# A change to a kernel

A Trainium2 kernel in raw Bass. Each change is traced through the code before it is run; then its result is given, and at the end why.

## The inputs

From the reference program:

~~~python
D_MODEL = 2048
BATCH = 1
SEQ = 256
DEPTH = 1
HEAD_DIM = 128
HA = 8
HA_KV = 2
H_IDX = 16
D_IDX = 64
TOPK_MAX = 256
HB = 8
ROPE_THETA = 500000.0
ROT_A = HEAD_DIM // 4
ROT_IDX = D_IDX // 4
Q_BLOCK = 128
D_FF = -(-8 * D_MODEL // (3 * 256)) * 256
D_PLE = 256
EPS = 1e-6
NEG_INF = float('-inf')
SPLIT_SIZES = (
    HA * HEAD_DIM,
    HA_KV * HEAD_DIM,
    HA_KV * HEAD_DIM,
    H_IDX * D_IDX,
    D_IDX,
    H_IDX,
    HB * HEAD_DIM,
    HB * HEAD_DIM,
    HB * HEAD_DIM,
    HB,
    D_MODEL,
    D_MODEL,
)
N_IN = sum(SPLIT_SIZES)
kernel_name = 'hybrid_dsa_fox_gated_block'
_drawn_inputs = setup_inputs
def setup_inputs(seed: int = 0) -> dict:
    key = jax.random.key(seed)
    ks = jax.random.split(key, 17)
    f32 = jnp.float32
    def normal(k, shape, fan_in):
        return jax.random.normal(k, shape, f32) * fan_in ** -0.5
    def gain(k, shape):
        return 1.0 + 0.05 * jax.random.normal(k, shape, f32)
    wa = HA * HEAD_DIM
    wb = HB * HEAD_DIM
    return {
        'x': jax.random.normal(ks[0], (BATCH, SEQ, D_MODEL), f32),
        'p': jax.random.normal(ks[1], (DEPTH, BATCH, SEQ, D_PLE), f32),
        'positions': jnp.broadcast_to(jnp.arange(SEQ, dtype=jnp.int32), (BATCH, SEQ)),
        'g_mix': gain(ks[2], (DEPTH, D_MODEL)),
        'w_in': normal(ks[3], (DEPTH, D_MODEL, N_IN), D_MODEL),
        'b_f': 1.0 + 0.5 * jax.random.normal(ks[4], (DEPTH, HB), f32),
        'w_o_a': normal(ks[5], (DEPTH, wa, D_MODEL), wa),
        'w_o_b': normal(ks[6], (DEPTH, wb, D_MODEL), wb),
        'w_out': normal(ks[7], (DEPTH, D_MODEL, D_MODEL), D_MODEL),
        'g_ffn': gain(ks[8], (DEPTH, D_MODEL)),
        'w_ffn_gate': normal(ks[9], (DEPTH, D_MODEL, D_FF), D_MODEL),
        'w_ffn_up': normal(ks[10], (DEPTH, D_MODEL, D_FF), D_MODEL),
        'w_ffn_down': normal(ks[11], (DEPTH, D_FF, D_MODEL), D_FF),
        'g_ple': gain(ks[12], (DEPTH, D_MODEL)),
        'w_ple_gate': normal(ks[13], (DEPTH, D_MODEL, D_MODEL), D_MODEL),
        'w_ple_proj': normal(ks[14], (DEPTH, D_PLE, D_MODEL), D_PLE),
        'g_final': gain(ks[15], (D_MODEL,)),
    }
def setup_inputs(seed=0):
    import zlib
    import numpy as np
    out = dict(_drawn_inputs(seed))
    spreads = {}
    factors = {'g_ple': 7.262}
    for name, (base, spread) in spreads.items():
        noise = np.random.default_rng([zlib.crc32(name.encode()), seed]).standard_normal(out[name].shape)
        drawn = base * np.exp(spread * noise) if base else spread * noise
        out[name] = jnp.asarray(drawn.astype(out[name].dtype))
    for name, factor in factors.items():
        out[name] = (out[name] * factor).astype(out[name].dtype)
    return out
~~~

## The kernel

This version passes the check below. Parts that the changes do not touch are left out, as marked.

~~~python
import concourse.bass as bass
from concourse import mybir
F32 = mybir.dt.float32
F32R = mybir.dt.float32r
I32 = mybir.dt.int32
ALU = mybir.AluOpType
ACT = mybir.ActivationFunctionType
AX_X = mybir.AxisListType.X
ds = bass.ds
P = 128
D_MODEL, TOK, D_FF, D_PLE = 2048, 256, 5632, 256
HA, HA_KV, H_IDX, D_IDX, HB, HEAD = 8, 2, 16, 64, 8, 128
# ... lines 13 to 22 left out
WIDE = 512
KW = 2
CHUNK = KC * GROUP
# ... lines 26 to 61 left out
PLE_CH = K_CH + 1
W_SLOTS, H_SLOTS = 12, 6
HALVES = (5, N_FFN - 5)
HALF = HALVES[0]
LAST_UNITS = (HALF - 1, N_FFN - 1)
GROUPS = 3
# ... lines 68 to 77 stand in the diff
I_DOWN_1 = I_REST + MIXED * HALVES[1]
I_PLE = I_DOWN_1 + 2 * STRIPS[1]
I_END = I_PLE + PLE_CH * N_WIDE
def unit_at(u):
    if u == 0:
        return 0
# ... lines 84 to 88 left out
def groups_of_strips(half):
    return [strips_at(half, m) + at for m in range(2) for at in DOWN_AT[half]]
# ... lines 91 to 118 left out
class Count:
# ... lines 120 to 125 left out
    def enter(self, i, steps, first=0):
        self.fixed -= first * steps
        self.start, self.steps, self.moving = self.fixed, steps, i * steps
    def leave(self, end):
        assert self.fixed - self.start == self.steps, self.fixed - self.start
        self.fixed, self.moving = self.start + end * self.steps, 0
def hybrid_layer(nc, c_rows, x, p, positions, g_mix, w_in, b_f, w_o_a, w_o_b, w_out, g_ffn, w_ffn_gate,
# ... lines 133 to 142 left out
    def sb(name, kb, shape, dt=F32):
        return nc.alloc_sbuf_tensor_at(name, [P, *shape], dt, offset=base + int(kb * 1024))
    x_tok = sb("x_tok", 0, [2, D_MODEL])
    heads_o = sb("heads_o", 16, [KT, 2 * TOK], F32R)
    xg = sb("xg", 16, [2, KT, TOK], F32R)
    junk = sb("junk", 16, [2, D_MODEL])
    hn = sb("hn", 48, [KT, 2 * TOK], F32R)
    mixed = sb("mixed", 48, [2, KT, TOK], F32R)
    ff = sb("ff", 48, [2, 4 * HALVES[1], TOK], F32R)
    x_sum = sb("x_sum", 84, [GROUPS, 2, 2, P])
# ... lines 153 to 158 stand in the diff
    h_ring = sb("h_ring", 112, [H_SLOTS, CHUNK], F32R)
    w_ring = sb("w_ring", 136, [W_SLOTS, CHUNK])
    l_ring = sb("l_ring", 136, [W_SLOTS, CHUNK], F32R)
    gates = sb("gates", 80, [2, 2, D_MODEL])
    q_idx = sb("q_idx", 80, [KT_O, TOK])
    rope = sb("rope", 104, [4, 2 * TOK])
# ... lines 165 to 229 left out
    acc = nc.alloc_psum_tensor("acc", [P, 4, 512], F32)
    side = nc.alloc_psum_tensor("side", [P, 4, 512], F32)
# ... lines 232 to 243 left out
    S = nc.alloc_semaphore
# ... lines 245 to 252 left out
    h_split, l_split, chunk_used = S("h_split"), S("l_split"), S("chunk_used")
# ... lines 254 to 276 left out
    t_sum, s_summed, xs_high, xs_ready = map(S, ("t_sum", "s_summed", "xs_high", "xs_ready"))
    d_first, d_step, d_free = S("d_first"), S("d_step"), S("d_free")
# ... lines 279 to 289 left out
    def _(sp):
        for n in range(N_WIDE):
            cols = slice(WIDE * n, WIDE * (n + 1))
            sp.dma_start(x_tok[:, :, cols], x_rows[:, :, cols]).then_inc(x_loaded[n], 16)
# ... lines 294 to 296 left out
        def load(j, src, n=CHUNK):
            parts = src.shape[1]
            sp.dma_start(ws[:, j, 0:n].rearrange("p (t n) -> p t n", t=parts), src).then_inc(w_loaded[j], 16)
# ... lines 300 to 332 left out
        for at, (n, c) in enumerate(OUT_ORDER):
# ... lines 334 to 337 left out
        def load_piece(i, src):
# ... lines 339 to 345 left out
            sp.dma_start(w_ring[:, j, :].rearrange("p (t n) -> p t n", t=src.shape[1]), src).then_inc(ring_loaded[j], 16)
# ... lines 347 to 370 left out
        def load_down(i, half, n, c):
            k = 4 * HALF * half + KW * c
            load_piece(i, wdown_t[:, k:k + KW, WIDE * n:WIDE * (n + 1)])
        def load_strips(half, m):
            i, n, groups = strips_at(half, m), 2 * m, DOWN_GROUPS[half]
            for e in range(5):
                load_down(i + e, half, n, groups + e)
            load_down(i + 5, half, n + 1 - half, (groups, groups + 5)[half])
            load_down(i + 6, half, n, 0)
            if half == 1 and m == 1:
                move_quads(sp, T_PLE, 0)
            load_down(i + 7, half, n + 1, 0)
            load_down(i + 10, half, n, groups + 5 + half)
            load_down(i + 11, half, n, groups + 6 + half)
            load_down(i + 12, half, n, 1)
            load_down(i + 13, half, n + 1, 1)
            if m == 0:
# ... lines 388 to 402 stand in the diff
            load_gate(c - 2, 0, c)
        load_up(4, 0, 2)
        load_up(5, 0, 3)
        load_gate(6, 0, 0)
        load_up(7, 0, 0)
        load_up(10, 0, 4)
# ... lines 409 to 425 left out
        for at, (n, c) in enumerate(PLE_ORDER):
# ... lines 427 to 443 left out
    def _(pool):
# ... lines 445 to 459 left out
        for at in (0, CAT - P):
# ... lines 461 to 467 left out
        for k, t in enumerate((turn, turn_1)):
            chain.step(pool.tensor_scalar(t[:, :, :], ang[:, :, :], 1.0 / two_pi, (0.25, 0.0)[k], ALU.mult, ALU.add))
            chain.step(pool.tensor_scalar(t[:, :, :], t[:, :, :], rounder, None, ALU.add))
            pool.tensor_scalar(t[:, :, :], t[:, :, :], rounder, None, ALU.subtract).then_inc(turns_ready, 1)
        pool.wait_ge(rope_done, 4)
        for e in range(STEPS_IDX):
            pool.wait_ge(dots_done, FREE + e)
            chain.step(pool.tensor_copy(qi_h[:, :], q_idx[:, e, :]))
            pool.tensor_tensor(qi_l[:, :], q_idx[:, e, :], qi_h[:, :].bitcast(F32), ALU.subtract).then_inc(staged, 1)
# ... lines 477 to 491 left out
    def _(act):
        chain = Count(act, act_step)
        def split_high(u, j):
            act.wait_ge(w_loaded[j], 16 * u)
            act.wait_ge(chunk_used, 4 * (u - 1) + j + 1)
            act.activation(hs[:, j, :], ws[:, j, :], ACT.Copy).then_inc(h_split, 1)
        def split_small(j):
            act.wait_ge(small_loaded[j], 2 * 16)
            act.activation(hs[:, j, 0:SMALL], ws_small[:, j, :], ACT.Copy).then_inc(h_split, 1)
        def take_lo(u_done, g, pair, scale=1.0, bank=acc, dst=None, when=None):
            act.wait_ge(chunk_used, 4 * (u_done + 1) if when is None else when)
            dst = lo[:, pair, :] if dst is None else dst
            act.activation(dst.rearrange("p (m n) -> p m n", m=2), bank[:, 2 * pair:2 * pair + 2, TOK:2 * TOK],
                           ACT.Copy, scale=scale).then_inc(lo_ready, 1)
# ... lines 506 to 512 left out
        act.activation(gains[:, 0:KT], side[:, 0, 0:KT], ACT.Copy).then_inc(gain_ready, 1)
# ... lines 514 to 522 left out
        def x_square(b):
            for n in range(N_WIDE):
                act.wait_ge(x_loaded[n], 16)
            act.activation(junk[:, b, :], x_tok[:, b, :], ACT.Square, accum_out=r_tok[:, b:b + 1]).then_inc(x_squares, 1)
# ... lines 527 to 537 left out
        act.activation(r_row[:, :], side[:, 1, 0:TOK], ACT.Copy).then_inc(r_row_ready, 1)
        act.wait_ge(chunk_used, SLOTS)
        act.activation(lo[:, 0, 0:TOK], acc[:, 0, TOK:2 * TOK], ACT.Copy).then_inc(lo_ready, 1)
# ... lines 541 to 548 left out
        act.activation(gains[:, KT:3 * KT], side[:, 0, KT:3 * KT], ACT.Copy).then_inc(more_ready, 1)
# ... lines 550 to 601 left out
        def head_units(u0, head0, pair0):
            with act.Fori(0, 2) as i:
                for e in range(4):
# ... lines 605 to 614 left out
                    act.activation(pt[:, :], side[:, 2, 0:CAT], ACT.Copy).then_inc(pt_ready, 1)
# ... lines 616 to 620 left out
                    act.activation(heads_o[:, ds(tile, 1), 0:TOK], side[:, 3, 0:TOK], ACT.Copy).then_inc(o_high, 1)
# ... lines 622 to 636 left out
        def mixed_high(n):
            act.wait_ge(moved, 16 * MOVES * (T_MIX + n + 1))
            act.activation(in_quads(mixed[:, 0, 4 * n:4 * n + 4, :]), by_tile(t_cols), ACT.Copy).then_inc(mix_high, 1)
# ... lines 640 to 651 left out
        def squares(stage, n):
            act.wait_ge(x_new, 4 * stage + n + 1)
            if stage + n > 0:
                act.wait_ge(x_sq, 8 * stage + 2 * n)
            for b in range(2):
                act.activation(sq[:, b, :], x_tok[:, b, WIDE * n:WIDE * (n + 1)], ACT.Square,
                               accum_out=parts_sq[:, stage, b, n:n + 1]).then_inc(x_sq, 1)
# ... lines 659 to 667 left out
        def piece_high(i):
            j = i % W_SLOTS
            act.wait_ge(ring_loaded[j], 16 * LOADS[i])
            if i >= H_SLOTS:
                act.wait_ge(chunk_used, C_FFN - H_SLOTS + i + 1)
            act.activation(h_ring[:, i % H_SLOTS, :], w_ring[:, j, :], ACT.Copy).then_inc(h_split, 1)
        def piece_highs(first, n):
            for i in range(first, first + n):
                piece_high(i)
        def upper_high(i):
            j, upper = i % W_SLOTS, slice(WIDE, CHUNK)
            act.wait_ge(ring_loaded[j], 16 * LOADS[i])
            act.wait_ge(chunk_used, C_FFN - H_SLOTS + i + 1)
            act.activation(h_ring[:, i % H_SLOTS, upper], w_ring[:, j, upper], ACT.Copy).then_inc(h_split, 1)
        def sums_high(i, sums):
            act.wait_ge(t_sum, sums)
            act.wait_ge(chunk_used, C_FFN - H_SLOTS + i + 1)
            act.activation(h_ring[:, i % H_SLOTS, :], w_ring[:, i % W_SLOTS, :], ACT.Copy).then_inc(h_split, 1)
# ... lines 686 to 691 left out
        for n in range(N_WIDE):
            split_and_move(C_OUT + 8 * n + 4, T_MIX + N_WIDE - 1 + n)
            if n == 0:
                mixed_high(N_WIDE - 1)
                act.wait_ge(p_t, 1)
                act.activation(p_cols[:, :, 0:TOK], side[:, 2, :].rearrange("p (m n) -> p m n", m=2), ACT.Copy).then_inc(p_high, 1)
# ... lines 698 to 704 left out
        def ff_hi(u):
            act.wait_ge(moved, (u + T_FF + 1) * (16 * MOVES))
            t = 4 * (u if u < HALF else u - HALF)
            act.activation(in_quads(ff[:, 0, t:t + 4, :]), by_tile(t_cols), ACT.Copy).then_inc(ff_high, 1)
        def first_highs():
            piece_highs(4, 2)
            act.wait_ge(s_summed, 1)
            act.activation(xs[:, 0, :, :, :], x_sum[:, :, :, :, :], ACT.Copy).then_inc(xs_high, 1)
# ... lines 713 to 722 left out
        def ff_unit(u):
# ... lines 724 to 728 left out
            else:
                summed_high(i + BLOCKS_AT[0])
                piece_highs(i + 8, 2)
                raw_high(i + BLOCKS_AT[1])
                summed_high(i + BLOCKS_AT[1])
                piece_highs(i + 14, 2)
# ... lines 735 to 738 left out
                piece_highs(i + 20, 2)
            piece_high(s)
# ... lines 741 to 743 left out
            act.activation(e_g[:, 0, :], side[:, 0, :], ACT.Copy).then_inc(e_first, 1)
            piece_highs(s + 1, 3)
            act.wait_ge(gate_sum, u + 1)
            for b in range(2):
                ins = act.activation(e_g[:, 2 * b, :], e_g[:, 2 * b, :], ACT.Silu, scale=rms[:, 0, 1, b:b + 1])
            ins.then_inc(ff_silu, 1)
            if last:
                piece_highs(s + 4, 2)
# ... lines 752 to 755 left out
        def strips(half, m):
            i, n = strips_at(half, m), 2 * m
            end = i + STRIPS[half]
            up = end - UP_FROM[half]
            if m == 0:
                act.wait_ge(s_summed, 2 + half)
                dst = (xd_high[:, :, :, :, :], xs[:, 0, :, :, :, :])[half]
                act.activation(dst, d_sum[:, 0:2 + half, :, :, :], ACT.Copy).then_inc(xs_high, 1)
            raw_high(i + DOWN_AT[half][0])
            if m == 0:
                move_quads(act, T_FF + LAST_UNITS[half], 1)
            summed_high(i + DOWN_AT[half][0])
            piece_high(i + 10)
            if m == 0:
                ff_hi(LAST_UNITS[half])
            piece_high(i + 11)
# ... lines 772 to 782 stand in the diff
            piece_highs(up, H_SLOTS)
            act.wait_ge(chunk_used, C_FFN + up)
            if m == 0:
                act.wait_ge(xs_ready, XS_OF[half])
            else:
                act.wait_ge((x_half, x_new)[half], (1, 5)[half])
# ... lines 789 to 802 stand in the diff
                piece_highs(strips_at(0, 1) + 4, 2)
        raw_high(I_REST + BLOCKS_AT[0])
        for u in range(HALF, N_FFN):
            ff_unit(u)
        for m in range(2):
            strips(1, m)
            if m == 0:
                piece_highs(strips_at(1, 1) + 4, 2)
        def ple_gate(n, b):
            act.activation(sig[:, b, :], acc[:, 2 * ((n + 1) % 2) + b, :], ACT.Sigmoid, scale=rms[:, 1, 1, b:b + 1]).then_inc(ple_sig, 1)
        for n in range(N_WIDE):
            i = I_PLE + PLE_CH * n
            if n == 1:
                piece_highs(i + 6, 2)
            elif n > 1:
                piece_highs(i + 4, 4)
            else:
                piece_high(i + 4)
                squares(1, 3)
                act.dma_start(g_out[:, :], g_final.partition_broadcast(P)).then_inc(g_out_loaded, 16)
                piece_highs(i + 5, 2)
                root(1)
                piece_highs(i + 7, 2)
                new_high(1, 3)
                piece_highs(i + 9, 6)
                act.wait_ge(rms_ready, 2)
            if n > 0:
                squares(2, n - 1)
                piece_highs(i + 8, min(5, I_END - i - 8))
# ... lines 832 to 839 left out
        def last_root(b, squares):
            act.wait_ge(x_sq, squares)
# ... lines 842 to 847 left out
        act.activation(sq[:, 0, :], x_tok[:, 0, WIDE * n:], ACT.Square, accum_out=parts_sq[:, 2, 0, n:n + 1]).then_inc(x_sq, 1)
# ... lines 849 to 855 left out
        for n in range(2):
            cols = slice(WIDE * n, WIDE * (n + 1))
            act.activation(out_tok[:, 1, cols], out_tok[:, 1, cols], ACT.Copy, scale=rms[:, 2, 1, 1:2]).then_inc(y_ready_1, 1)
# ... lines 859 to 861 left out
    def _(dve):
        chain = Count(dve, dve_step)
        def split_low(u, j):
            dve.wait_ge(h_split, 4 * u + j + 1)
            dve.tensor_tensor(ls[:, j, :], ws[:, j, :], hs[:, j, :].bitcast(F32), ALU.subtract).then_inc(l_split, 1)
        def split_small(j):
            dve.wait_ge(h_split, j + 1)
            dve.tensor_tensor(ls[:, j, 0:SMALL], ws_small[:, j, :], hs[:, j, 0:SMALL].bitcast(F32), ALU.subtract).then_inc(l_split, 1)
# ... lines 870 to 890 left out
        for t in range(KT // 2):
            dve.wait_ge(hn_high, 2 * t + 2)
            for m in range(2):
                k = 2 * t + m
                dve.scalar_tensor_tensor(hn[:, k, TOK:2 * TOK], x_bank(t)[:, m * TOK:(m + 1) * TOK], gains[:, k:k + 1],
                                         hn[:, k, 0:TOK].bitcast(F32), ALU.mult, ALU.subtract).then_inc(hn_ready, 1)
# ... lines 897 to 917 left out
        dve.tensor_scalar(f_w[F_ROWS, 0, :], s_a[F_ROWS, 0:TOK], bias_f[F_ROWS, 0:1], None, ALU.add).then_inc(f_z, 1)
# ... lines 919 to 934 left out
        for m in range(2):
            dve.tensor_tensor(kib[D_IDX * m:D_IDX * (m + 1), m * TOK:(m + 1) * TOK], s_b[k_rows, 0:TOK],
                              s_b[k_rows, TOK:2 * TOK], ALU.add).then_inc(small_s, 1)
        def split_keys():
            dve.tensor_copy(kib_h[:, :], kib[:, :]).then_inc(small_s, 1)
            dve.wait_ge(small_s, 3)
            dve.tensor_tensor(kib_l[:, :], kib[:, :], kib_h[:, :].bitcast(F32), ALU.subtract).then_inc(small_s, 1)
        def forget_exp():
            dve.wait_ge(f_e, 1)
            dve.tensor_scalar(f_w[F_ROWS, 3, :], f_w[F_ROWS, 2, :], 1.0, None, ALU.add).then_inc(f_l, 1)
        def forget_sums():
# ... lines 946 to 948 left out
            dve.tensor_tensor_scan(c_sum[F_ROWS, :], f_w[F_ROWS, 3, :], f_w[F_ROWS, 2, :], 0.0, ALU.mult, ALU.add).then_inc(f_c, 1)
# ... lines 950 to 955 left out
        def rotate(dst, t, table, swap, mask_rows):
# ... lines 957 to 960 left out
            dve.tensor_tensor(dst[rows], two(t[rows, :]), two(s_b[rows, :]), ALU.add).then_inc(rope_done, 1)
# ... lines 962 to 981 left out
        def indexer_units(u0, dst, scale, step0):
            with dve.Fori(0, 2) as i:
                chain.enter(i, 8)
                for e in range(2):
# ... lines 986 to 989 left out
                    pair, tiles = (u0 + e) % 2, dst[:, ds((e + i * 2) * 2, 2), :]
# ... lines 991 to 993 left out
                    dve.tensor_tensor(tiles, tiles, each_two(r_row), ALU.mult).then_inc(combined, 1)
# ... lines 995 to 1029 left out
        def head_units(u0, head0, per_pass):
            forget = head0 == 0
            with dve.Fori(0, 2) as i:
                chain.enter(i, per_pass)
                for e in range(4):
# ... lines 1035 to 1056 left out
                    dve.tensor_tensor(heads_o[:, ds(tile, 1), TOK:2 * TOK], side[:, 3:4, 0:TOK],
                                      heads_o[:, ds(tile, 1), 0:TOK].bitcast(F32), ALU.subtract).then_inc(o_ready, 1)
# ... lines 1059 to 1097 left out
        def mixed_low(n):
            dve.wait_ge(mix_high, n + 1)
            dve.tensor_tensor(in_quads(mixed[:, 1, 4 * n:4 * n + 4, :]), by_tile(t_cols),
                              in_quads(mixed[:, 0, 4 * n:4 * n + 4, :].bitcast(F32)), ALU.subtract).then_inc(mix_ready, 1)
        for n in range(N_WIDE):
# ... lines 1103 to 1116 left out
            dve.tensor_tensor(mix_b[:, :, :], mix_b[:, :, :], mix_a[:, :, :], ALU.add).then_inc(mix_s, 1)
# ... lines 1118 to 1128 left out
        def new_x(stage, n, pair):
            cols = slice(WIDE * n, WIDE * (n + 1))
            dve.tensor_tensor(x_tok[:, :, cols], acc[:, 2 * pair:2 * pair + 2, :], x_tok[:, :, cols], ALU.add).then_inc(x_new, 1)
            dve.wait_ge(x_new, 4 * stage + n + 1)
            turn_quads(x_tok, WIDE * n)
        def row_sums(stage):
            dve.wait_ge(x_sq, 8 * (stage + 1))
            dve.tensor_reduce(sum_sq[:, stage, :], parts_sq[:, stage, :, :], AX_X, ALU.add).then_inc(sq_sum, 1)
# ... lines 1137 to 1139 left out
        def piece_low(i):
            j = i % W_SLOTS
            dve.wait_ge(h_split, C_FFN + i + 1)
            dve.tensor_tensor(l_ring[:, j, :], w_ring[:, j, :], h_ring[:, i % H_SLOTS, :].bitcast(F32),
                              ALU.subtract).then_inc(l_split, 1)
        def piece_lows(first, n):
            for i in range(first, first + n):
                piece_low(i)
        def upper_low(i):
            j, upper = i % W_SLOTS, slice(WIDE, CHUNK)
            dve.wait_ge(h_split, C_FFN + i + 1)
            dve.tensor_tensor(l_ring[:, j, upper], w_ring[:, j, upper], h_ring[:, i % H_SLOTS, upper].bitcast(F32),
                              ALU.subtract).then_inc(l_split, 1)
        def halves(t):
            return t.rearrange("p (m n) -> p m n", m=2)
        def sums_1_3(i):
# ... lines 1156 to 1160 left out
            dve.tensor_tensor(halves(w_ring[:, t, :]), by_block[:, 0:4:3, :], by_block[:, 2:3, :].broadcast_to([P, 2, WIDE]),
                              ALU.subtract).then_inc(t_sum, 1)
        def sum_2(i):
            dve.wait_ge(chunk_used, C_FFN - W_SLOTS + i + 4)
            dve.wait_ge(t_sum, SUMS_BEFORE[i] + 1)
            dve.tensor_tensor(w_ring[:, (i + 3) % W_SLOTS, 0:WIDE], w_ring[:, (i + 1) % W_SLOTS, WIDE:CHUNK],
                              w_ring[:, (i + 2) % W_SLOTS, 0:WIDE], ALU.add).then_inc(t_sum, 1)
        def sum_4(i):
            t = (i + 3) % W_SLOTS
            dve.wait_ge(t_sum, SUMS_BEFORE[i] + 2)
            dve.tensor_tensor(w_ring[:, t, WIDE:CHUNK], w_ring[:, i % W_SLOTS, WIDE:CHUNK], w_ring[:, t, 0:WIDE],
                              ALU.subtract).then_inc(t_sum, 1)
        def raw_low(i):
            dve.wait_ge(t_sum, SUMS_BEFORE[i] + 3)
            piece_low(i)
# ... lines 1176 to 1183 stand in the diff
            chain.step(dve.tensor_tensor(t[:, :, 0, 1, :], t[:, :, 0, 0, :], t[:, :, 0, 1, :], ALU.subtract))
        def block_sums_1_3(t):
            chain.step(dve.tensor_tensor(t[:, :, 0, 0, :], t[:, :, 1, 1, :], t[:, :, 0, 0, :], ALU.subtract))
            dve.tensor_tensor(t[:, :, 1, 0, :], t[:, :, 1, 0, :], t[:, :, 0, 0, :], ALU.subtract).then_inc(s_summed, 1)
        for n in range(N_WIDE):
            if n < N_WIDE - 1:
                split_chunks(C_OUT + 8 * n + 4, 4)
            else:
                split_chunks(C_OUT + 8 * n + 4, 2)
                sum_parts(x_sum[:, :, :, :, :], xg, GROUPS)
                block_sums_0_2(x_sum[:, :, :, :, :])
                block_sums_1_3(x_sum[:, :, :, :, :])
                split_chunks(C_OUT + 8 * n + 6, 2)
            if n == 0:
                mixed_low(N_WIDE - 1)
                dve.wait_ge(p_high, 1)
                dve.tensor_tensor(p_cols[:, :, TOK:2 * TOK], two(side[:, 2, :]), p_cols[:, :, 0:TOK].bitcast(F32),
                                  ALU.subtract).then_inc(p_ready, 1)
# ... lines 1202 to 1205 left out
            else:
                piece_lows(0, 4)
            dve.wait_ge(chunk_used, C_OUT + OUT_DONE[n])
            new_x(0, n, (n + 1) % 2)
        def ff_low(u):
            dve.wait_ge(ff_high, u + 1)
            t = 4 * (u if u < HALF else u - HALF)
            dve.tensor_tensor(in_quads(ff[:, 1, t:t + 4, :]), by_tile(t_cols),
                              in_quads(ff[:, 0, t:t + 4, :].bitcast(F32)), ALU.subtract).then_inc(ff_ready, 1)
        def up_sums(u):
            dve.wait_ge(chunk_used, C_FFN + unit_end(u))
            dve.tensor_tensor(e_u[:, :, :], e_u[:, :, :], acc[:, 0:2, :], ALU.add).then_inc(up_sum, 1)
        def up_product(u):
            dve.wait_ge(up_sum, u + 1)
            dve.wait_ge(ff_silu, u + 1)
            for b in range(2):
                ins = dve.scalar_tensor_tensor(e_u[:, b, :], e_u[:, b, :], rms[:, 0, 1, b:b + 1], e_g[:, 2 * b, :],
                                               ALU.mult, ALU.mult)
            ins.then_inc(ff_s, 1)
        def first_lows():
# ... lines 1226 to 1230 left out
            dve.wait_ge(xs_high, 1)
            dve.tensor_tensor(xs[:, 1, :, :, :], x_sum[:, :, :, :, :], xs[:, 0, :, :, :].bitcast(F32), ALU.subtract).then_inc(xs_ready, 1)
# ... lines 1233 to 1247 left out
        def ff_unit(u):
# ... lines 1249 to 1277 left out
            steps = 2 * u
            dve.tensor_tensor(e_g[:, 1, :], e_g[:, 0, :], side[:, 1, :], ALU.add).then_inc(e_step, 1)
            dve.wait_ge(e_step, steps + 1)
            dve.tensor_tensor(e_g[:, 2, :], e_g[:, 1, :], side[:, 2, :], ALU.add).then_inc(e_step, 1)
            dve.wait_ge(e_step, steps + 2)
            dve.tensor_tensor(e_u[:, :, :], e_g[:, 1:3, :], side[:, 3:4, :].broadcast_to([P, 2, WIDE]),
                              ALU.subtract).then_inc(e_ready, 1)
            dve.wait_ge(e_ready, u + 1)
            dve.tensor_tensor(e_g[:, 0:3:2, :], e_g[:, 0:3:2, :], acc[:, 2:4, :], ALU.add).then_inc(gate_sum, 1)
            piece_lows(s + 1, 2)
            up_sums(u)
            if last:
                piece_low(s + 3)
                up_product(u)
            else:
                sums_1_3(s + BLOCKS_AT[0])
                piece_low(s + 3)
# ... lines 1295 to 1302 left out
            if u == LAST_UNITS[half] - 2 - half:
                if half == 1:
                    dve.wait_ge(xs_ready, 3)
                dve.wait_ge(ff_ready, u)
                sum_parts(d, ff, GROUPS)
            elif u == LAST_UNITS[half] - 1 - half:
                block_sums_0_2(d)
            elif u == LAST_UNITS[1] - 1:
                block_sums_1_3(d)
        for u in range(HALF):
            ff_unit(u)
        def strips(half, m):
            i, n = strips_at(half, m), 2 * m
            end = i + STRIPS[half]
            up = end - UP_FROM[half]
            evicted = (x_half, x_new)[half]
            lower, upper = (slice(WIDE * (n + e), WIDE * (n + e + 1)) for e in range(2))
            steps = 4 * (2 * half + m)
            if m == 0:
                piece_lows(i + 4, 2)
            first = i + DOWN_AT[half][0]
            sums_1_3(first)
            sum_2(first)
            if m == 0:
                dve.wait_ge(xs_high, XS_OF[half])
                high = (xd_high[:, :, :, :, :], xs[:, 0, :, :, :, :])[half]
                low = (xd_low[:, :, :, :, :], xs[:, 1, :, :, :, :])[half]
                dve.tensor_tensor(low, d_sum[:, 0:2 + half, :, :, :], high.bitcast(F32), ALU.subtract).then_inc(xs_ready, 1)
            sum_4(first)
            raw_low(first)
# ... lines 1333 to 1348 stand in the diff
            if half == 1 and m == 1:
                new_low(1, 1)
# ... lines 1351 to 1377 stand in the diff
            if half == 1:
                dve.wait_ge(x_new, 4 + n + 2)
                turn_quads(x_tok, WIDE * (n + 1))
        for m in range(2):
            strips(0, m)
            if m == 0:
                piece_lows(strips_at(0, 1) + 4, 2)
# ... lines 1385 to 1391 left out
        for m in range(2):
            strips(1, m)
            if m == 0:
                piece_lows(strips_at(1, 1) + 4, 2)
        dve.wait_ge(x_new, 8)
        for n in range(N_WIDE):
# ... lines 1398 to 1400 left out
            if n == 0:
                row_sums(1)
                piece_lows(i + 4, 3)
                inverse(1)
                piece_lows(i + 7, 2)
                new_low(1, 3)
                piece_lows(i + 9, 6)
            elif n == 1:
                piece_lows(i + 6, 2)
            else:
                piece_lows(i + 4, 4)
            if n > 0:
                piece_lows(i + 8, min(5, I_END - i - 8))
            if n < N_WIDE - 1:
# ... lines 1415 to 1417 left out
                dve.tensor_tensor(x_tok[:, :, cols], ple[:, :, :], x_tok[:, :, cols], ALU.add).then_inc(x_new, 1)
# ... lines 1419 to 1421 left out
                for b in range(2):
                    dve.tensor_tensor(out_tok[:, b, cols], x_tok[:, b, cols], g_out[:, cols], ALU.mult).then_inc(y_scaled, 1)
# ... lines 1424 to 1427 left out
        dve.tensor_scalar(so_far[:, :], sum_sq[:, 2, :], 1.0 / D_MODEL, EPS, ALU.mult, ALU.add).then_inc(sq_sum, 1)
        def last_residual(b):
# ... lines 1430 to 1432 left out
            dve.tensor_tensor(x_tok[:, b, cols], ple[:, b, :], x_tok[:, b, cols], ALU.add).then_inc(x_new, 1)
# ... lines 1434 to 1439 left out
        dve.tensor_tensor(out_tok[:, 0, cols], x_tok[:, 0, cols], g_out[:, cols], ALU.mult).then_inc(y_scaled, 1)
        last_inverse(0)
        dve.wait_ge(y_scaled, 2 * N_WIDE - 1)
        for half in range(2):
# ... lines 1444 to 1449 left out
        dve.scalar_tensor_tensor(out_tok[:, 1, cols], x_tok[:, 1, cols], rms[:, 2, 1, 1:2], g_out[:, cols], ALU.mult, ALU.mult).then_inc(y_ready_0, 1)
# ... lines 1451 to 1453 left out
    def _(pe):
        def bank_free(g):
            pe.wait_ge(combined, g - 1)
        def consume(u, j, bank, banks, tiles, src, first, last, width=GROUP):
# ... lines 1458 to 1485 left out
        def unit(u, g, src, pair, between=None, needs=None):
# ... lines 1487 to 1556 left out
        def by_token(at, slot, tiles, src, banks, first, last, width=WIDE):
# ... lines 1558 to 1669 left out
        for at, (n, c) in enumerate(OUT_ORDER):
# ... lines 1671 to 1684 left out
        gate_banks, up_banks = pair_of(acc, 1), pair_of(acc, 0)
        whole, going, second = (True, True), (False, False), (False, True)
        def tiles_of_chunk(c):
            return range(KW * c, KW * (c + 1))
        def product(bank, x, i, half, start, stop):
            at = slice(WIDE * half, WIDE * (half + 1))
            w_h, w_l = h_ring[:, i % H_SLOTS, at], l_ring[:, i % W_SLOTS, at]
# ... lines 1692 to 1696 left out
        def seven_products(i, block, sums, first, last, closes=False, up_free=None):
# ... lines 1698 to 1707 left out
        def block_products(u, g):
            def block(q, b):
                return [xg[:, part, KW * g + q, b * P:(b + 1) * P] for part in range(2)]
            def sums(q, b):
                return [xs[:, part, g, q, b, :] for part in range(2)]
            if g == 0 and u == 0:
                pe.wait_ge(p_ready, 1)
                pe.wait_ge(xs_ready, 1)
            elif g == 0 and u == HALF:
                pe.wait_ge(d_free, 2)
            elif g == 0:
# ... lines 1719 to 1723 left out
                seven_products(unit_at(u) + BLOCKS_AT[g], block, sums, g == 0, g == GROUPS - 1, closes=g == GROUPS - 1, up_free=up_free)
        def strip_products(half, m, g):
            def block(q, b):
                return [ff[:, part, KW * g + q, b * P:(b + 1) * P] for part in range(2)]
            def sums(q, b):
                if half == 0 and g == 2:
# ... lines 1730 to 1742 stand in the diff
            if half == 0:
                seven_products(at, block, sums, g == 0, last, closes=last)
            else:
                seven_products(at, block, sums, g == 0, last, closes=last, up_free=(up_sum, done) if m == 0 else (x_new, 6))
        def ff_unit(u):
            i = unit_at(u)
# ... lines 1749 to 1752 left out
            for c in range(3, 7):
                piece_by_token(i + c - 3, tiles_of_chunk(c), xg, gate_banks, whole if c == 3 else going, False)
            block_products(u, 0)
            piece_by_token(i + 8, tiles_of_chunk(7), xg, gate_banks, going, False)
            piece_by_token(i + 9, tiles_of_chunk(3), xg, up_banks, second, False)
            block_products(u, 1)
            piece_by_token(i + 14, tiles_of_chunk(4), xg, up_banks, going, False)
            piece_by_token(i + 15, tiles_of_chunk(5), xg, up_banks, going, False)
            block_products(u, 2)
            piece_by_token(i + 20, tiles_of_chunk(6), xg, up_banks, going, False)
            piece_by_token(i + 21, tiles_of_chunk(7), xg, up_banks, going, True)
        def gate_chunk(i, c, first=False, last=False):
            piece_by_token(i, tiles_of_chunk(c), xg, gate_banks, whole if first else going, last)
        def up_chunk(i, c, first=False, last=False):
            piece_by_token(i, tiles_of_chunk(c), xg, up_banks, whole if first else going, last)
        pe.wait_ge(x_new, 3)
        pe.wait_ge(xg_ready, 12)
        gate_chunk(0, 2, first=True)
# ... lines 1771 to 1773 left out
        up_chunk(4, 2, first=True)
# ... lines 1775 to 1786 left out
        def down_chunk(i, half, m, c, banks, first, last):
            if m == 0:
                pe.wait_ge(ff_ready, HALF * half + (KW * c + 1) // 4 + 1)
            piece_by_token(i, tiles_of_chunk(c), ff, banks, first, last)
        def strips(half, m):
            i, groups = strips_at(half, m), DOWN_GROUPS[half]
            end = i + STRIPS[half]
# ... lines 1794 to 1797 left out
            for e in range(5):
                down_chunk(i + e, half, m, groups + e, gate_banks, whole if e == 0 else going, False)
            if half == 0:
                pe.wait_ge(*((up_sum, HALF) if m == 0 else (x_half, 2)))
                down_chunk(i + 5, half, m, groups, up_banks, whole, False)
            else:
                down_chunk(i + 5, half, m, groups + 5, gate_banks, going, False)
            strip_products(half, m, 0)
            down_chunk(i + 10, half, m, groups + 5 + half, gate_banks, going, False)
            down_chunk(i + 11, half, m, groups + 6 + half, gate_banks, going, False)
            strip_products(half, m, 1)
# ... lines 1809 to 1817 stand in the diff
        for m in range(2):
            strips(0, m)
        for u in range(HALF, N_FFN):
            ff_unit(u)
        for m in range(2):
            strips(1, m)
        for at, (n, c) in enumerate(PLE_ORDER[0:len(PLE_ORDER) - CLOSING]):
            i, pair = I_PLE + at, (n + 1) % 2
            if c == 0:
                if n < 2:
                    pe.wait_ge(x_new, 7 + n)
                else:
                    pe.wait_ge(ple_out, n - 1)
                if n == 0:
                    pe.wait_ge(p_ready, 1)
                piece_by_token(i, range(KT_PLE), p_cols, pair_of(side, pair), whole, True)
            else:
                if n == 0:
                    pe.wait_ge(xg_ready, KT + KW * c)
                piece_by_token(i, tiles_of_chunk(c - 1), xg, pair_of(acc, pair), whole if c == 1 else going, c == K_CH)
        closing_chunks(I_END - PLE_CH, range(PLE_CH - CLOSING, PLE_CH), xg, pair_of(acc, N_WIDE % 2))
    block.__exit__(None, None, None)
def rope_constants():
    import numpy as np
# ... lines 1842 to 1845 left out
        half = rot // 2
        for at in starts:
# ... lines 1848 to 1868 left out
~~~

## The check

Each version is built for the chip and then run in the instruction-level simulator with its race detector on. The run must end, and the outputs must be finite and agree with the reference within bounds. A version can fail by a data race, a semaphore race, a deadlock, NaN or inf, wrong values, a read of memory that it has not written, or a refusal by the build. The simulator fills memory that was never written with NaN and refuses most reads of bytes that still belong to an earlier tile.

## Change 1, to the kernel above

~~~diff
--- before.py
+++ after.py
@@ -68,10 +68,10 @@
 FIRST_AT, BLOCKS_AT = (6, 12), (4, 10, 16)
 FIRST, MIXED = 2 * K_CH + 2 * len(FIRST_AT), 2 * K_CH + 2 * GROUPS
 DOWN_CH = tuple(2 * units for units in HALVES)
-DOWN_GROUPS = (3, 3)
-DOWN_AT = ((6, 12, 17), (6, 12, 18))
+DOWN_GROUPS = (3, 4)
+DOWN_AT = ((6, 12, 17), (6, 12, 18, 24))
 STRIPS = tuple(2 * (DOWN_CH[half] + DOWN_GROUPS[half]) for half in range(2))
-UP_FROM = (5, 8)
+UP_FROM = (5, 4)
 XS_OF = (2, 4)
 I_DOWN_0 = FIRST + MIXED * (HALF - 1)
 I_REST = I_DOWN_0 + 2 * STRIPS[0]
@@ -153,6 +153,9 @@
     xs = sb("xs", 96, [2, GROUPS, 2, 2, P], F32R)
     xd_high = sb("xd_high", 68, [2, 2, 2, P], F32R)
     xd_low = sb("xd_low", 92, [2, 2, 2, P], F32R)
+    d_last = sb("d_last", 28, [1, 2, 2, P])
+    xd_last = sb("xd_last", 30, [2, 2, P], F32R)
+    xd_last_low = sb("xd_last_low", 44, [2, 2, P], F32R)
     xd_more = sb("xd_more", 184, [2, 2, 2, P], F32R)
     d_sum = sb("d_sum", 198, [GROUPS, 2, 2, P])
     e_g = sb("e_g", 188, [3, WIDE])
@@ -388,15 +391,18 @@
                 move_quads(sp, T_FF + LAST_UNITS[half], 0)
             elif half == 1:
                 move_quads(sp, T_PLE + 1, 0)
-            if half == 0:
-                load_down(i + 16, half, n + 1, groups + 1)
-            else:
-                load_down(i + 16, half, n, 11)
-                load_down(i + 17, half, n + 1, groups)
+            load_down(i + 16, half, n + 1, groups + 1 - half)
+            if half == 1:
+                load_down(i + 17, half, n + 1, groups + 1)
                 if m == 1:
                     move_quads(sp, T_PLE + 1, 1)
             load_down(i + DOWN_AT[half][2], half, n, 2)
             load_down(i + DOWN_AT[half][2] + 1, half, n + 1, 2)
+            if half == 1:
+                load_down(i + 22, half, n + 1, groups + 2)
+                load_down(i + 23, half, n + 1, groups + 3)
+                load_down(i + 24, half, n, 3)
+                load_down(i + 25, half, n + 1, 3)
             for e in range(UP_FROM[half]):
                 load_down(i + STRIPS[half] - UP_FROM[half] + e, half, n + 1, DOWN_CH[half] - UP_FROM[half] + e)
         for c in range(2, 6):
@@ -772,11 +778,16 @@
             for at in DOWN_AT[half][1:]:
                 raw_high(i + at)
                 summed_high(i + at)
-                if at != DOWN_AT[half][2]:
-                    piece_highs(i + at + 4, DOWN_AT[half][2] - at - 4)
+                if at == 12:
+                    piece_highs(i + 16, 1 + half)
                     if half == 0 and m == 0:
                         act.wait_ge(ff_ready, HALF)
                         act.activation(xd_more[:, 0, :, :, :], d_sum[:, 2, :, :, :], ACT.Copy).then_inc(xs_high, 1)
+                    elif m == 0:
+                        act.wait_ge(s_summed, 4)
+                        act.activation(xd_last[:, :, :], d_last[:, 0, :, :, :], ACT.Copy).then_inc(xs_high, 1)
+                elif at == 18:
+                    piece_highs(i + 22, 2)
             if half == 1 and m == 1:
                 new_high(1, 1)
                 squares(1, 1)
@@ -789,14 +800,17 @@
                 if half == 1:
                     act.wait_ge(x_sq, 12)
             act.activation(e_g[:, 0, :], side[:, 0, :], ACT.Copy).then_inc(d_first, 1)
-            if half == 1:
-                piece_highs(up + H_SLOTS, 3)
+            if half == 0:
+                piece_high(end + 1)
+            else:
                 move_quads(act, T_PLE + n, 1)
-                squares(1, n)
-            piece_highs(end + 1, 2)
+            piece_high(end + 2)
             if half == 1:
                 new_high(1, n)
             piece_high(end + 3)
+            if half == 1:
+                act.wait_ge(d_step, 4 * (2 * half + m + 1))
+                squares(1, n)
         for m in range(2):
             strips(0, m)
             if m == 0:
@@ -1176,8 +1190,8 @@
             upper_low(i + 1)
         def summed_low(i):
             piece_lows(i + 2, 2)
-        def sum_parts(t, src, groups):
-            tiles = src[:, 0, 0:2 * groups, :].bitcast(F32), src[:, 1, 0:2 * groups, :].bitcast(F32)
+        def sum_parts(t, src, groups, first=0):
+            tiles = [src[:, part, 2 * first:2 * (first + groups), :].bitcast(F32) for part in range(2)]
             chain.step(dve.tensor_tensor(t.rearrange("p g k b n -> p (g k) (b n)"), *tiles, ALU.add))
         def block_sums_0_2(t):
             chain.step(dve.tensor_tensor(t[:, :, 1, 1, :], t[:, :, 0, 1, :], t[:, :, 1, 1, :], ALU.add))
@@ -1333,16 +1347,24 @@
             summed_low(first)
             if m == 0:
                 ff_low(LAST_UNITS[half])
+            if half == 1 and m == 0:
+                sum_parts(d_last[:, :, :, :, :], ff, 1, 3)
+                block_sums_0_2(d_last[:, :, :, :, :])
+                block_sums_1_3(d_last[:, :, :, :, :])
             for at in DOWN_AT[half][1:]:
                 sums_1_3(i + at)
-                if at != DOWN_AT[0][2]:
+                if at != 17:
                     piece_low(i + at - 2)
                 sum_2(i + at)
                 piece_low(i + at - 1)
                 sum_4(i + at)
                 raw_low(i + at)
                 summed_low(i + at)
-                if half == 0 and m == 0 and at != DOWN_AT[0][2]:
+                if half == 1 and m == 0 and at == 12:
+                    dve.wait_ge(xs_high, 5)
+                    dve.tensor_tensor(xd_last_low[:, :, :], d_last[:, 0, :, :, :], xd_last[:, :, :].bitcast(F32),
+                                      ALU.subtract).then_inc(xs_ready, 1)
+                elif half == 0 and m == 0 and at == 12:
                     dve.wait_ge(xs_high, 3)
                     dve.tensor_tensor(xd_more[:, 1, :, :, :], d_sum[:, 2, :, :, :], xd_more[:, 0, :, :, :].bitcast(F32),
                                       ALU.subtract).then_inc(xs_ready, 1)
@@ -1351,27 +1373,25 @@
             piece_lows(up, H_SLOTS)
             dve.wait_ge(d_first, 2 * half + m + 1)
             dve.tensor_tensor(e_g[:, 1, :], e_g[:, 0, :], side[:, 1, :], ALU.add).then_inc(d_step, 1)
-            piece_low(up + 6)
             dve.wait_ge(d_step, steps + 1)
             dve.tensor_tensor(e_g[:, 2, :], e_g[:, 1, :], side[:, 2, :], ALU.add).then_inc(d_step, 1)
-            piece_low(up + 7)
             dve.wait_ge(d_step, steps + 2)
             dve.tensor_tensor(x_tok[:, :, lower], e_g[:, 0:3:2, :], x_tok[:, :, lower], ALU.add).then_inc(d_step, 1)
-            dve.tensor_tensor(x_tok[:, :, upper], e_g[:, 1:3, :], x_tok[:, :, upper], ALU.add).then_inc(d_step, 1)
-            if half == 1:
-                piece_low(end)
-            dve.wait_ge(d_step, steps + 4)
-            dve.tensor_tensor(x_tok[:, :, upper], x_tok[:, :, upper], side[:, 3:4, :].broadcast_to([P, 2, WIDE]),
-                              ALU.subtract).then_inc(d_free, 1)
+            if half == 0:
+                piece_low(end + 1)
+            dve.wait_ge(d_step, steps + 3)
             dve.tensor_tensor(x_tok[:, :, lower], acc[:, 2:4, :], x_tok[:, :, lower], ALU.add).then_inc(evicted, 1)
             if half == 1:
                 dve.wait_ge(x_new, 4 + n + 1)
                 turn_quads(x_tok, WIDE * n)
-            if half == 0:
-                piece_low(end + 3)
-            else:
-                piece_lows(end + 1, 3)
+            dve.tensor_tensor(x_tok[:, :, upper], e_g[:, 1:3, :], x_tok[:, :, upper], ALU.add).then_inc(d_step, 1)
+            piece_low(end + 2)
+            dve.wait_ge(d_step, steps + 4)
+            dve.tensor_tensor(x_tok[:, :, upper], x_tok[:, :, upper], side[:, 3:4, :].broadcast_to([P, 2, WIDE]),
+                              ALU.subtract).then_inc(d_free, 1)
+            if half == 1:
                 new_low(1, n)
+            piece_low(end + 3)
             dve.wait_ge(d_free, 2 * half + m + 1)
             dve.wait_ge(chunk_used, C_FFN + end)
             dve.tensor_tensor(x_tok[:, :, upper], acc[:, 0:2, :], x_tok[:, :, upper], ALU.add).then_inc(evicted, 1)
@@ -1730,13 +1750,15 @@
                     return [xd_more[:, part, q, b, :] for part in range(2)]
                 if half == 0:
                     return [xd[:, g, q, b, :] for xd in (xd_high, xd_low)]
+                if g == 3:
+                    return [xd[:, q, b, :] for xd in (xd_last, xd_last_low)]
                 return [xs[:, part, g, q, b, :] for part in range(2)]
             done = LAST_UNITS[half] + 1
             if g == 0 and m == 0:
                 pe.wait_ge(e_ready, done)
                 pe.wait_ge(xs_ready, XS_OF[half])
-            elif g == 2 and m == 0 and half == 0:
-                pe.wait_ge(xs_ready, 3)
+            elif g == 2 + half and m == 0:
+                pe.wait_ge(xs_ready, 3 + 2 * half)
             elif g == 0:
                 pe.wait_ge(d_free, 2 * half + 1)
             at, last = strips_at(half, m) + DOWN_AT[half][g], g == DOWN_GROUPS[half] - 1
@@ -1809,9 +1831,13 @@
             if half == 0:
                 down_chunk(i + 16, half, m, groups + 1, up_banks, going, False)
             else:
-                down_chunk(i + 16, half, m, 11, gate_banks, going, False)
-                down_chunk(i + 17, half, m, groups, up_banks, second, False)
+                down_chunk(i + 16, half, m, groups, up_banks, second, False)
+                down_chunk(i + 17, half, m, groups + 1, up_banks, going, False)
             strip_products(half, m, 2)
+            if half == 1:
+                down_chunk(i + 22, half, m, groups + 2, up_banks, going, False)
+                down_chunk(i + 23, half, m, groups + 3, up_banks, going, False)
+                strip_products(half, m, 3)
             for e in range(UP_FROM[half]):
                 c = DOWN_CH[half] - UP_FROM[half] + e
                 down_chunk(end - UP_FROM[half] + e, half, m, c, up_banks, going, e == UP_FROM[half] - 1)
~~~

### Trace

**1. Diff, hunk by hunk.**
- Constants: `DOWN_GROUPS` (3,4), a fourth `DOWN_AT[1]` entry 24, `UP_FROM` (5,4).
- Three buffers: `d_last` at 28, `xd_last` at 30, `xd_last_low` at 44.
- SP: loads of half 1 at 16, 17 and 22 to 25.
- ACT: pieces in the `at` loop, cast of `d_last` (`s_summed` 4, `xs_high`), end of strip reordered, `squares` behind `d_step`.
- DVE: `sum_parts` takes `first`; sums and low part of `d_last`; eviction reordered over `d_step`, `d_free`, x_new/x_half.
- PE: fourth `strip_products`, an `xs_ready` wait of 5, upper chunks reassigned.

**2. Ring positions.** `HALVES` is (5,6), so `DOWN_CH` is (10,12) and `STRIPS` is (26,32). `I_DOWN_0` = 20+88 = 108, `I_REST` = 160, `I_DOWN_1` = 292, `I_PLE` = 356. A half-1 strip uses 0-5, 6-9, 10-11, 12-15, 16-17, 18-21, 22-23, 24-27, 28-31: 32 positions. Half 0 still ends with 21-25.

**3. Does every K chunk get multiplied once?** Half 1, lower columns: 4 to 8 at e = 0..4, 9 at position 5, 10 and 11 at positions 10 and 11, and 0 to 3 in groups. Upper: `groups + 1 - half` = 4 at 16, 5 at 17, 6 and 7 at 22 and 23, 8 to 11 at the end. PE names the same chunks at the same positions. Half 0 loads 4 at 16, as PE expects. Coverage is complete.

**4. Piece order on ACT.** Half 1: 6,7, 8,9, 10, 11, 12-15, `piece_highs(i + 16, 1 + half)` gives 16,17, then 18-21, 22,23, 24-27, then `piece_highs(up, 6)` gives 28 to end+1, then end+2, end+3. Half 0: 16 alone, 17-20, 21 to end, then end+1, +2, +3. No position is skipped or doubled, so the `h_split` counts keep their meaning.

**5. Piece order on DVE.** At 12: lows 10, 11. At 18: 16, 17. At 24: 22, 23. Half 0 at 17 skips `at-2` and does 16. The ending is 28 to end+1, end+2, end+3; half 0 has end+1, end+2, end+3. This matches ACT. Raw pairs start at 316 and 348, slots 4 and 0, so a pair does not wrap in 12 slots. `LOADS` and `SUMS_BEFORE` are left out; `groups_of_strips` reads `DOWN_AT`.

**6. Do the new buffers damage xg?** xg spans 16 to 48 KiB, a tile being 1 KiB; part 1 starts at 32. `d_last` and `xd_last`, 2 KiB each, cover high tiles 12-15, and `xd_last_low` covers low tiles 12,13. PE last reads those in unit 10. DVE passed `dve.wait_ge(chunk_used, C_FFN + unit_end(u))` in `up_sums(10)` before writing `d_last`; ACT writes `xd_last` after `s_summed` 4, which inherits that order. On the other side, `new_high` and `new_low` of `(1,0)`, `(1,1)` and `(1,2)` cover tiles 0-11 only (16-28 and 32-44). Tiles 12-15 come with n = 3 in the PLE stage, fed by `turn_quads` after the upper eviction of strip (1,1), itself behind `chunk_used` `C_FFN + end`. All PE reads of group 3 precede that.

**7. Is the source of d_last right?** `sum_parts(d_last, ff, 1, 3)` slices tiles 6:8; PE's block reads `KW * g + q` = 6,7. These come from unit 6, long finished. The output rearranges to [P,2,256], equal to the slices. The block sums go through `chain.step`, so same-engine dependence has a semaphore, as the Trainium skill's VectorE page requires.

**8. Counts.** `s_summed`: 1, 2, 3, then 4. `xs_high`: 1, 2, 3 (`xd_more`), 4, 5. `xs_ready` likewise. PE waits 3+2·1 = 5 at g = 3, m = 0; half 0 waits 3 at g = 2. The operand `xd_last[:, :, :]` leaves the fourth dim implied, which NumPy-like indexing gives whole. It matches `d_last[:, 0, :, :, :]` at [P,2,2,P].

**9. Does the d_last exchange block?** ACT waits for `s_summed` 4 after piece 17; DVE issues those sums before its loop. DVE waits for `xs_high` 5 after lows 12-15; ACT's piece 17 needs position 11 consumed, whose low DVE already made. Position 11 reads chunk 11 and needs `ff_ready` 11, from `ff_low(10)`, also before the loop. There is no cycle. Position 5 now reads chunk 9 and needs `ff_ready` 10, unit 9; its call is in left-out lines of `ff_unit`, but only the last unit is handled in the strips.

**10. PSUM groups.** Gate banks open at e = 0 with `whole` and close in group 3, since `last` is `DOWN_GROUPS - 1`. One up bank opens in group 0 behind `up_free`; the other opens with `second` at 16, still after group 0. Up closes at e = 3. ACT's read of side waits for `C_FFN + up`, which is all of 24-27.

**11. Eviction.** `d_step` increments are e_g1, e_g2, lower, upper. The lower final add waits `steps + 3`, after the lower add completes. The upper add follows, then `steps + 4` before the side bank 3 subtraction, then `d_free`, then `C_FFN + end`. While DVE reads acc[2:4], PE writes up banks 0:2, which are different banks. The next gate start is guarded in left-out lines. Could ACT overwrite e_g early? The next strip's copy waits for x_half 1 or x_new 5, and writes only e_g[0], whose last reader is the completed lower add; the upper add reads rows 1 and 2.

**12. squares and sq.** The place of `sq` is left out, perhaps over e_g. ACT waits for `d_step` 12 at m = 0 and 16 at m = 1, so the upper read of e_g is done. The m = 1 copy into e_g waits for x_sq 12 = 8+2+2, reached by `squares(1,1)`.

**13. Could the reordered tail deadlock?** ACT `move_quads` needs DVE's turn, which follows lows through end+1, already split. DVE's end+2 needs ACT's end+2, after the move. `new_high(1,0)` needs SP's half of the move, after load i'+6, which needs end-6 consumed; that is position 26, already used. `new_low` follows `new_high`, and low end+3 follows high end+3. ACT then waits for `d_step`, issued earlier on DVE. For m = 1 the SP move sits among left-out PLE loads; a load twelve ahead needs only old positions.

**14. Weighing.** No fault was found. The riskiest new access is `xd_last` inside xg tiles 14 and 15, closed before by the `unit_end` wait and after by the `C_FFN + end` wait ahead of the last turn. What remains is in left-out lines: the load tables, any alias of a ring slot after `I_PLE` moved by four, and where `sq` lies. The forecast is a pass.

Verdict before the run: it passes the check (chance of passing: 82 in 100).

### Result

The version failed with a data race.

~~~text
PsumBankConflict: PSUM bank conflict (core 0): DVE READ(side) and the earlier PE WRITE(side) both use PSUM bank 7, partitions 0-31, and nothing orders them: the earlier instruction is PE instruction #6206 and engine DVE is only synchronized with PE instructions through #6158.
Prior Instruction I-15127 :  PE Matmult out=[dt.float32@side_set+1536:[[2048, 128], [1, 512]]] in=[dt.float32r@l_ring_68_set+8704:[[12288, 128], [1, 512]], dt.float32r@p_cols_110_set+640:[[1024, 128], [1, 128]]] start_tensor_calc=False stop_tensor_calc=True tile_size=(128, 128) tile_position=(0, 0)  update:S[chunk_used]++1
Current Instruction I-7501 : DVE TensorTensor wait:S[d_step]>=16 out=[dt.float32@x_tok_49_set+1536:[[4096, 128], [2048, 2], [1, 512]]] in=[dt.float32@x_tok_49_set+1536:[[4096, 128], [2048, 2], [1, 512]], dt.float32@side_set+1536:[[2048, 128], [0, 2], [1, 512]]] op=AluOpType.subtract  update:S[d_free]++1
~~~

## Trying a fix

The message names the DVE subtraction that waits for `d_step` 16, so strip (1,1), and reads `side[:, 3:4, :]`, PSUM bank 7. The earlier write is a PE matmul with `p_cols` into `side` at 1536, which is the PLE chunk n = 0, c = 0: `pair` is (0+1)%2 = 1, banks 2 and 3 of `side`. PE enters it behind `x_new` 7. That is the lower eviction of strip (1,1), 4+2+1. The change moved the subtraction and its `d_free` increment behind this eviction, so `x_new` 7 no longer says that bank 3 has been read. Strip (1,1) raises `d_free` to 2·1+1+1 = 4. PE needs that count before its first PLE product. A wait there keeps the new eviction order. The printed `side` users at strips m = 1 and unit `HALF` already wait for `d_free`; PLE n = 1 waits for `x_new` 8.

~~~diff
--- before.py
+++ after.py
@@ -1856,4 +1856,5 @@
                     pe.wait_ge(ple_out, n - 1)
                 if n == 0:
+                    pe.wait_ge(d_free, 4)
                     pe.wait_ge(p_ready, 1)
                 piece_by_token(i, range(KT_PLE), p_cols, pair_of(side, pair), whole, True)
~~~

`d_free` reaches 4 only when the last subtraction has completed, so the PE write is ordered after the read. The new risk is a cycle: before that subtraction DVE makes `piece_low(end + 2)`. The high part of that piece waits for `chunk_used` at `C_FFN + end - 3`, already reached, and for a quad move fed by `x_new` 7. Neither needs a PLE product. Left-out loads or another hidden alias remain the main doubt, and a pass is likely. Chance of passing: 86 in 100.

The patched version passed the check.

The pass bears out the cause: the added wait orders the first PLE product behind the last read of side bank 3. It cures the fault and adds one wait. The forecast called the count `C_FFN + end - 3` already reached, which no earlier wait shows: `piece_high(end + 1)` waits only for `C_FFN + end - 4`. The one further chunk is at position end - 4, whose high and low parts are issued before, and its consumption needs no PLE product, so there is still no cycle there. The patched version was not run on a chip. It gives up the overlap of that product with DVE's `turn_quads` of the lower columns, upper add, `piece_low(end + 2)` and the subtraction. The subtraction could instead go back ahead of the lower eviction, at the price of part of the new order.

## Why change 1 failed

The rule, from the Trainium skill's PSUM page, is that a PE write and a DVE read of one bank and quadrant must be ordered by a semaphore. Before the change the subtraction stood ahead of the lower eviction on DVE, so the eviction's count implied it. On a chip the overlap could raise a collision error, or PLE products could be subtracted in place of the strip's sum.

The trace in hindsight. Step 11 went wrong. It lists the new order, the lower add before `steps + 4` and `d_free`, but asks only about the acc banks and who overwrites `e_g`. It never asks which PE wait on `x_new` had relied on the old order.

Step 11 also says "The next gate start is guarded in left-out lines", although the subtraction that it has just listed still reads side bank 3. After strip (1,1) the guard is printed: `pe.wait_ge(x_new, 7 + n)`, followed by a product into `pair_of(side, pair)`. Counting `x_new` to 7 and seeing no `d_free` wait there would have shown the race. The second strip of each half and unit 5 do wait for `d_free` before reusing side, and that contrast was available too.

Step 14 ranked the risk at `xd_last` and among left-out lines, while the fault lay in printed ones. The positions of step 2 hold, as do the `xs_high` and `xs_ready` counts of step 8.

To carry over. When a change moves an incrementing instruction ahead of another on the same engine, list every wait on that semaphore and check whether an access behind the wait conflicts with an access of the overtaken instruction; in PSUM, two engines in one bank and quadrant conflict whichever bytes they touch.
